# A change to a kernel

A Trainium2 kernel in Tile. Each change is traced through the code before it is run; then its result is given, and at the end why.

## The inputs

From the reference program:

~~~python
D_MODEL = 1024
BATCH = 1
SEQ = 1024
DEPTH = 4
N_MIXERS = 4
EPS = 1e-6
CONV_WIDTH = 1024
CONV_K = 3
FOX_HEADS = 8
FOX_HEAD_DIM = 128
FOX_WIDTH = FOX_HEADS * FOX_HEAD_DIM
Q_BLOCK = 128
GDN_HEADS = 8
GDN_HEAD_DIM = 128
GDN_WIDTH = GDN_HEADS * GDN_HEAD_DIM
GDN_CONV_K = 4
GDN_CHUNK = 64
SWA_HEADS = 16
SWA_KV_HEADS = 4
SWA_GROUP = SWA_HEADS // SWA_KV_HEADS
SWA_HEAD_DIM = 64
SWA_WIDTH = SWA_HEADS * SWA_HEAD_DIM
SWA_KV_WIDTH = SWA_KV_HEADS * SWA_HEAD_DIM
WINDOW = 128
ROPE_THETA = 10000.0
N_CONV_LAYERS = (DEPTH + 3) // 4
N_FOX_LAYERS = (DEPTH + 2) // 4
N_GDN_LAYERS = (DEPTH + 1) // 4
N_SWA_LAYERS = DEPTH // 4
kernel_name = "hybrid_interleaved_mixers"
_drawn_inputs = setup_inputs
def setup_inputs(seed: int = 0) -> dict:
    key = jax.random.key(seed)
    ks = jax.random.split(key, 24)
    f32 = jnp.float32
    D = D_MODEL
    def lin(k, shape):
        return jax.random.normal(k, shape, f32) * (shape[-2] ** -0.5)
    x = jax.random.normal(ks[0], (BATCH, SEQ, D), f32)
    offset = jax.random.randint(ks[1], (BATCH, 1), 0, 1024, dtype=jnp.int32)
    positions = offset + jnp.arange(SEQ, dtype=jnp.int32)[None, :]
    norm_w = 1.0 + 0.1 * jax.random.normal(ks[2], (DEPTH, D), f32)
    final_norm_w = 1.0 + 0.1 * jax.random.normal(ks[3], (D,), f32)
    conv_w_in = lin(ks[4], (N_CONV_LAYERS, D, 4 * CONV_WIDTH))
    conv_w_conv = jax.random.normal(ks[5], (N_CONV_LAYERS, CONV_K, CONV_WIDTH), f32) * (CONV_K ** -0.5)
    conv_w_out = lin(ks[6], (N_CONV_LAYERS, CONV_WIDTH, D))
    fox_w_in = lin(ks[7], (N_FOX_LAYERS, D, 4 * FOX_WIDTH + FOX_HEADS))
    fox_b_f = jax.random.uniform(ks[8], (N_FOX_LAYERS, FOX_HEADS), f32, 1.0, 5.0)
    fox_w_out = lin(ks[9], (N_FOX_LAYERS, FOX_WIDTH, D))
    gdn_w_in = lin(ks[10], (N_GDN_LAYERS, D, 4 * GDN_WIDTH + 2 * GDN_HEADS))
    gdn_w_conv = jax.random.normal(ks[11], (N_GDN_LAYERS, GDN_CONV_K, 3 * GDN_WIDTH), f32) * (GDN_CONV_K ** -0.5)
    gdn_a_log = jnp.log(jax.random.uniform(ks[12], (N_GDN_LAYERS, GDN_HEADS), f32, 1.0, 16.0))
    dt = jnp.exp(jax.random.uniform(ks[13], (N_GDN_LAYERS, GDN_HEADS), f32, math.log(1e-3), math.log(1e-1)))
    gdn_dt_bias = dt + jnp.log(-jnp.expm1(-dt))
    gdn_norm_w = 1.0 + 0.1 * jax.random.normal(ks[14], (N_GDN_LAYERS, GDN_HEAD_DIM), f32)
    gdn_w_out = lin(ks[15], (N_GDN_LAYERS, GDN_WIDTH, D))
    swa_w_in = lin(ks[16], (N_SWA_LAYERS, D, 2 * SWA_WIDTH + 2 * SWA_KV_WIDTH))
    swa_sinks = 0.5 * jax.random.normal(ks[17], (N_SWA_LAYERS, SWA_HEADS), f32)
    swa_w_out = lin(ks[18], (N_SWA_LAYERS, SWA_WIDTH, D))
    return {"x": x, "positions": positions, "norm_w": norm_w, "final_norm_w": final_norm_w,
            "conv_w_in": conv_w_in, "conv_w_conv": conv_w_conv, "conv_w_out": conv_w_out,
            "fox_w_in": fox_w_in, "fox_b_f": fox_b_f, "fox_w_out": fox_w_out,
            "gdn_w_in": gdn_w_in, "gdn_w_conv": gdn_w_conv, "gdn_a_log": gdn_a_log, "gdn_dt_bias": gdn_dt_bias,
            "gdn_norm_w": gdn_norm_w, "gdn_w_out": gdn_w_out,
            "swa_w_in": swa_w_in, "swa_sinks": swa_sinks, "swa_w_out": swa_w_out}
def setup_inputs(seed=0):
    import zlib
    import numpy as np
    out = dict(_drawn_inputs(seed))
    spreads = {}
    factors = {'swa_sinks': 22.402}
    for name, (base, spread) in spreads.items():
        noise = np.random.default_rng([zlib.crc32(name.encode()), seed]).standard_normal(out[name].shape)
        drawn = base * np.exp(spread * noise) if base else spread * noise
        out[name] = __import__('jax').numpy.asarray(drawn.astype(out[name].dtype))
    for name, factor in factors.items():
        out[name] = (out[name] * factor).astype(out[name].dtype)
    return out
~~~

## The kernel

This version passes the check below. Parts that the changes do not touch are left out, as marked.

~~~python
import itertools
import math
from contextlib import ExitStack
import numpy as np
import concourse.bass as bass
import concourse.tile as tile
from concourse import bass_utils, mybir
from concourse.masks import make_identity
from concourse._compat import with_exitstack
F32 = mybir.dt.float32
F32R = mybir.dt.float32r
I32 = mybir.dt.int32
# ... lines 13 to 16 left out
DRAM = bass.MemoryType.DRAM
P = 128
D = 1024
S = 1024
NC_ = D // P
NH = 2
HT = S // NH
EPS = 1e-6
WB = 6
EB = 6
# ... lines 27 to 35 left out
class Core:
    def __init__(self, ctx, tc, a):
# ... lines 38 to 43 left out
        self.wp = ec(tc.tile_pool(name="wp", bufs=1))
        self.wk = ec(tc.tile_pool(name="wk", bufs=1))
        self.small = ec(tc.tile_pool(name="small", bufs=2))
        self.ps = ec(tc.tile_pool(name="ps", bufs=1, space=PSUM))
        self.dram = ec(tc.tile_pool(name="dram", bufs=1, space=DRAM))
        self.hhi = [[self.place("hhi", c, h, F32R) for h in range(NH)] for c in range(NC_)]
        self.hlo = [[self.place("hlo", c, h, F32R) for h in range(NH)] for c in range(NC_)]
        self.Y = [[self.place("y", c, h) for h in range(NH)] for c in range(NC_)]
# ... lines 52 to 62 left out
    def place(self, nm, c, h, dt=F32):
        return self.act.tile([P, HT], dt, name=f"{nm}{c}_{h}")
    def params(self):
# ... lines 66 to 69 left out
        self.pcol, at = {}, 0
        for nm, r in rows:
            src = a[nm].flatten().rearrange("(r p) -> r p", p=P)
            nc.sync.dma_start(out=prow[at:at + r, :], in_=src)
            self.pcol[nm] = at
            at += r
        taps = self.tmp("hf", 2)[:96, :P]
# ... lines 77 to 89 left out
    def col(self, nm, i):
        j = self.pcol[nm] + i
        return self.par[:, j:j + 1]
    def psum(self, tag, bufs=None):
        n = {"pj": 3, "tr": 2}.get(tag, 1) if bufs is None else bufs
        return self.ps.tile([P, 512], F32, name="ps_" + tag, tag=tag, bufs=n)
    def load_w(self, src, cols=P, eng=None, keep=None):
        return [self.load_wk(src[j * 512:(j + 1) * 512, :], cols, eng, None if keep is None else f"{keep}_{j}")
                for j in range(2)]
    def load_wk(self, src, cols, eng=None, keep=None):
        return self.split_w(self.raw_wk(src, cols), cols, eng, keep)
    def raw_wk(self, src, cols):
        raw = self.wp.tile([P, 4, P], F32, name="wraw", bufs=3)
        self.nc.sync.dma_start(out=raw[:, :, :cols], in_=src.rearrange("(c p) n -> p c n", p=P))
        return raw
    def split_w(self, raw, cols, eng=None, keep=None):
        nc = self.nc
        if keep is None:
            hi = self.wp.tile([P, 4, P], F32R, name="whi", bufs=WB)
            lo = self.wp.tile([P, 4, P], F32R, name="wlo", bufs=WB)
        else:
            hi, lo = (self.fin.tile([P, 4, P], F32R, name=f"w{q}{keep}") for q in "hl")
        nc.scalar.copy(hi[:, :, :cols], raw[:, :, :cols])
        (eng or nc.gpsimd).tensor_tensor(lo[:, :, :cols], raw[:, :, :cols], hi[:, :, :cols].bitcast(F32), op=ALU.subtract)
        return hi, lo
    def proj(self, w, half, m=P):
        return finish(self.proj_steps(w, half, m))
    def proj_steps(self, w, half, m=P, ps=None, cs=range(NC_), ts=slice(0, HT)):
        nc = self.nc
        ps = self.psum("pj") if ps is None else ps
        for c in cs:
            hi, lo = w[c // 4]
            hi, lo = hi[:, c % 4, :m], lo[:, c % 4, :m]
            xhi, xlo = self.hhi[c][half][:, ts], self.hlo[c][half][:, ts]
            o = ps[:m, :ts.stop - ts.start]
            nc.tensor.matmul(o, hi, xhi, start=(c == 0), stop=False)
            nc.tensor.matmul(o, hi, xlo, start=False, stop=False)
# ... lines 127 to 151 stand in the diff
            self.nc.sync.dma_start(out=t, in_=src[r * 512:(r + 1) * 512, c0:c0 + P].rearrange("(c p) n -> p c n", p=P))
            return t
        own = lambda: p.tile([P, 4, P], F32, name="wr", bufs=4)
        shared = lambda: self.wp.tile([P, 4, P], F32, name="wraw", bufs=3)
        return [load(own(), 0, a), load(shared(), 1, b), load(own(), 0, b), load(shared(), 1, a)]
    def split_quad(self, p, raws):
        nc = self.nc
        a0, b1, b0, a1 = raws
# ... lines 160 to 163 left out
        nc.vector.tensor_tensor(b0, a0, b0, op=ALU.subtract)
        nc.vector.tensor_tensor(a0, s1, a0, op=ALU.subtract)
# ... lines 166 to 168 left out
        nc.vector.tensor_tensor(a1, a1, a0, op=ALU.subtract)
        yield self.split_w(a1, P)
        yield self.split_w(b1, P)
    def quad_steps(self, p, ws):
        nc = self.nc
        h = lambda cs, half: [(self.hhi[c][half], self.hlo[c][half]) for c in cs]
        lo4, hi4 = range(4), range(4, 8)
        e = lambda: p.tile([P, HT], F32, name="e", bufs=EB)
        def product(ps, x, start, stop):
            whi, wlo = next(ws)
# ... lines 179 to 186 left out
        nc.scalar.copy(p1, X)
        yield None
        Z = self.psum("pj")
        product(Z, self.mix[0], True, True)
        p5 = e()
        nc.scalar.copy(p5, Z)
        yield None
        product(X, self.mix[1], False, True)
        u2 = e()
        nc.scalar.copy(u2, X)
        yield None
        Y = self.psum("pj")
        product(Y, h(hi4, 0), True, True)
        nc.vector.tensor_tensor(p1, Y, p1, op=ALU.add)
        yield 0, p1
        product(X, self.mix[2], False, True)
# ... lines 203 to 209 left out
    def tmp(self, name, bufs=1):
        return self.wk.tile([P, HT], F32, name=name, tag=name, bufs=bufs)
# ... lines 212 to 215 left out
        ps = yield from self.proj_steps(w, half)
        y = self.Y[c][half]
        nc.scalar.activation(y, ps, AF.Tanh, scale=0.5)
        nc.vector.scalar_tensor_tensor(y, y, 1.0, ps, op0=ALU.add, op1=ALU.mult)
    def split_y(self, c, half, eng=None, y=None):
        nc = self.nc
        y = self.Y[c][half] if y is None else y
        nc.scalar.copy(self.hhi[c][half], y)
        (eng or nc.vector).tensor_tensor(self.hlo[c][half], y, self.hhi[c][half].bitcast(F32), op=ALU.subtract)
# ... lines 225 to 231 left out
    def rms_rows(self, rs):
# ... lines 233 to 237 left out
        rb = self.psum("tr")
        nc.tensor.matmul(rb, self.ones, dg[:, :, :], start=True, stop=True)
        return rb
    def norm_half(self, layer, half, rs):
        nc = self.nc
        rb = self.rms_rows(rs)
        for c in range(NC_):
            hf = self.tmp("xr" if c % 2 else "hf", 2)
# ... lines 246 to 248 left out
            eng = nc.gpsimd if c % 2 else nc.vector
            eng.tensor_tensor(self.hlo[c][half], hf, self.hhi[c][half].bitcast(F32), op=ALU.subtract)
    def start(self, layer, wsrc, st):
        nc = self.nc
        x = self.a["x"]
        E = mybir.EngineType
        scratch = itertools.cycle(("t", "e", "e", "e"))
        bufs = {"t": 2, "e": EB}
        xb, raws = [], []
        for b in range(8):
            xb.append(st.tile([P, D], F32, name="xb", bufs=8))
            n = 2 if b == 3 else 1
            for q in range(n):
                qs = slice(q * D // n, (q + 1) * D // n)
                nc.sync.dma_start(out=xb[b][:, qs], in_=x[0, b * P:(b + 1) * P, qs])
            if b == 3:
                prow = self.params()
            for i in {3: (0, 1, 2), 7: (3,)}.get(b, ()) if wsrc else ():
                raws.append(self.raw_wk(wsrc[i // 2][i % 2 * 512:(i % 2 + 1) * 512, :], P))
        self.pre = []
        ssqs, rss, pts = [], [], [{}, {}]
        def stats(half, b, qs, q):
            src = xb[half * 4 + b][:, qs]
            jk = st.tile([P, D], mybir.dt.bfloat16, name="e", bufs=EB)[:, qs]
            ssq = ssqs[half][:, b, q:q + 1]
            if q:
                nc.vector.tensor_tensor_reduce(jk, src, src, 1.0, 0.0, ALU.mult, ALU.add, ssq)
            else:
                nc.scalar.activation(jk, src, AF.Square, accum_out=ssq)
        def turn(half, b, c):
            pt = pts[half][c]
            nc.tensor.transpose(pt[:, b * P:(b + 1) * P], xb[half * 4 + b][:, c * P:(c + 1) * P], self.ident)
        def arrive(half, c):
            if c >= NC_:
# ... lines 283 to 287 left out
            nc.scalar.copy(self.Y[c][half], pts[half][c])
        with self.tc.manual_schedule(engines={E.PE, E.Activation, E.DVE}):
            for half in range(NH):
                ssqs.append(self.small.tile([P, 4, 2], F32, name="ssq"))
            for c, t in enumerate(("sc", "sc", "ov", "pj", "pj", "pj")):
                pts[0][c] = self.psum(t, {"sc": 2}.get(t))
            for b in range(4):
                for q in range(2):
                    stats(0, b, slice(q * 512, (q + 1) * 512), q)
                for c in pts[0]:
                    turn(0, b, c)
            sm = self.small.tile([P, 4], F32, name="sm")
            nc.vector.tensor_tensor(sm, ssqs[0][:, :, 0], ssqs[0][:, :, 1], op=ALU.add)
            rs = self.rstd_from(sm, 4)
# ... lines 302 to 308 stand in the diff
            self.pre.append([self.split_w(raw, P) for raw in raws[2:3]])
            for half in range(NH):
# ... lines 311 to 318 stand in the diff
                        arrive(half, c + (2 if half else AHEAD))
                        lows.append((c, hf))
                    if c:
                        e, hf = lows.pop(0)
                        nc.vector.tensor_tensor(self.hlo[e][half], hf, self.hhi[e][half].bitcast(F32), op=ALU.subtract)
                    if half == 0 and c in (1, 2, 3, 4):
                        stats(1, c - 1, slice(0, D), 0)
                    if half == 0 and c == 4:
                        self.pre[1] += [self.split_w(raw, P) for raw in raws[3:]]
                    if half == 0 and c == 5:
                        rs = self.rstd_from(ssqs[1][:, :, 0], 4)
                    if half == 0 and c == 7:
                        rb = self.rms_rows(rs)
                        self.rb.append(rb)
# ... lines 333 to 335 left out
    def residual(self, c):
        for half in range(NH):
            self.nc.sync.dma_start(out=self.xd[c][half], in_=self.Y[c][half])
    def out_half(self, half, wload, nxt):
        nc = self.nc
        last = nxt is None
        acc = self.tmp("acc")
        ots = {}
        early = []
        for fo in range(0 if half else 3):
            w = wload(fo)
            early.append((w, (yield from self.proj_steps(w, half, cs=range(NC_ - 1)))))
        if early:
            yield 0
        for fo in range(NC_):
            xr = self.tmp("xr", 2)
            nc.sync.dma_start(out=xr, in_=self.xd[fo][half])
            if early:
                w, ps = early.pop(0)
                ps = yield from self.proj_steps(w, half, ps=ps, cs=(NC_ - 1,))
            else:
                w = wload(fo, fo if last and fo > 5 else None)
                if last and fo > 5:
                    self.kept[fo] = w
                ps = yield from self.proj_steps(w, half)
            y = self.Y[fo][half]
            nc.vector.tensor_tensor(y, ps, xr, op=ALU.add)
            if not last:
                nc.sync.dma_start(out=self.xd[fo][half], in_=y)
            if fo == 0:
                nc.scalar.activation(acc, y, AF.Square)
            else:
                sq = self.tmp("hf", 2)
# ... lines 369 to 383 left out
    def out_last(self, wload):
# ... lines 385 to 388 left out
        for qr in range(2):
            ts = slice(qr * 256, (qr + 1) * 256)
            bs = range(2 * qr, 2 * qr + 2)
            acc = self.tmp("acc")[:, 0:256]
            order = [6, 7, 4, 5, 0, 1, 2, 3]
            for i, fo in enumerate(order):
                xr = self.tmp("xr", 2)[:, 0:256]
# ... lines 396 to 399 left out
                ps = yield from self.proj_steps(w[fo], 1, ts=ts)
                if ends:
                    ends.pop(0)()
                y = self.Y[fo][1][:, ts]
                nc.vector.tensor_tensor(y, ps[:, 0:256], xr, op=ALU.add)
                if i == 0:
                    nc.scalar.activation(acc, y, AF.Square)
                else:
                    sq = self.tmp("hf", 2)[:, 0:256]
                    nc.scalar.activation(sq, y, AF.Square)
                    nc.vector.tensor_tensor(acc, acc, sq, op=ALU.add)
                nc.scalar.mul(y, y, self.col("final_norm_w", fo))
# ... lines 412 to 414 left out
            ends.append(lambda acc=acc, rs=rs: rs.append(self.stats(acc, 2)))
            ends.append(lambda bs=bs, rs=rs: self.rows_late(ots, 1, bs, 0, rs[0]))
        for e in ends:
            e()
    def stats(self, acc, n):
        st = self.psum("ov")
        for b in range(n):
            self.nc.tensor.transpose(st[:, b * P:(b + 1) * P], acc[:, b * P:(b + 1) * P], self.ident)
        ss = self.small.tile([P, 4], F32, name="ss")[:, 0:n]
        self.nc.vector.tensor_reduce(ss, st[:, 0:n * P].rearrange("p (b k) -> p b k", k=P), axis=AX.X, op=ALU.add)
        return self.rstd_from(ss, n)
    def rows_early(self, ots, half, bs, q):
        for b in bs:
            ots[b] = self.fin.tile([P, D], F32, name="ot", bufs=6)
            pt = self.out_rows(half, b, q)
            (self.nc.scalar.copy if b % 2 else self.nc.vector.tensor_copy)(ots[b][:, q * 512:(q + 1) * 512], pt)
    def rows_late(self, ots, half, bs, q, rs):
        nc = self.nc
        pts = [self.out_rows(half, b, q) for b in bs]
        for x in (1 - q, q):
            for i, b in enumerate(bs):
# ... lines 436 to 438 left out
                src = pts[i] if x == q else o
                if b % 2:
                    nc.scalar.mul(o, src, r)
                else:
                    nc.vector.tensor_scalar(o, src, r, None, op0=ALU.mult)
                nc.sync.dma_start(out=self.a["out"][0, t0:t0 + P, x * 512:(x + 1) * 512], in_=o)
    def out_rows(self, half, b, q):
        pt = self.psum("tr") if b % 2 else self.psum("sc", 2)
        for c in range(4):
            self.nc.tensor.transpose(pt[:, c * P:(c + 1) * P], self.Y[q * 4 + c][half][:, b * P:(b + 1) * P], self.ident)
        return pt
# ... lines 450 to 470 stand in the diff
            t = p.tile([P, HT], F32, name="t", bufs=2)
            nc.scalar.mul(t, u[:, h * HT:(h + 1) * HT], taps[0])
            nc.vector.scalar_tensor_tensor(t, u[:, 1 + h * HT:1 + (h + 1) * HT], taps[1], t, op0=ALU.mult, op1=ALU.add)
            nc.vector.scalar_tensor_tensor(t, u[:, 2 + h * HT:2 + (h + 1) * HT], taps[2], t, op0=ALU.mult, op1=ALU.add)
            return t, ins
        def new_u():
# ... lines 477 to 510 stand in the diff
            for n, (f, q) in enumerate(quads):
                more = n + 1 < len(quads)
                if more:
                    (ca, cb), c0 = columns(*quads[n + 1])
                    raws = k.raw_quad(p, w_in, ca + c0, cb + c0)
                    nxt = k.split_quad(p, raws)
                if not q:
                    u, cs, ts = new_u(), {}, {}
                def operands():
                    if ready:
                        yield ready.pop(0)
                    yield from ws
                for j, got in enumerate(k.quad_steps(p, operands())):
                    if got is not None:
                        o, t = got
                        h = o % 2
                        if q == 0:
                            if o < 2:
                                cs[h] = t
                            else:
                                cs[2 + h] = t
# ... lines 532 to 538 stand in the diff
                            nc.vector.tensor_tensor(ts[h], ts[h], t, op=ALU.mult)
                        else:
                            sz = t if o == 3 else p.tile([P, HT], F32, name="e", bufs=EB)
                            nc.scalar.activation(sz, t, AF.Silu)
                            cs[h] = sz
                    if not more:
# ... lines 545 to 554 stand in the diff
                if more:
                    ws, ready = nxt, [next(nxt)]
            k.split_y(7, 0)
            for g in range(4):
                k.hhi[g][1], k.hlo[g][1] = (k.place(nm, g, 1, F32R) for nm in ("hhi", "hlo"))
            for g in range(NC_):
                k.split_y(g, 1)
    yield
def layer_fox(k, out):
    nc = k.nc
    w_in = k.a["fox_w_in"][0]
    sc = 1.0 / math.sqrt(128.0)
    wload = lambda j, hd: k.load_w(w_in[:, j * 1024 + hd * P:j * 1024 + (hd + 1) * P])
    with k.tc.tile_pool(name="fx", bufs=1) as p:
        def keys(w, h):
# ... lines 570 to 572 left out
            nc.scalar.copy(hi, ps)
            nc.vector.tensor_tensor(lo, ps, hi.bitcast(F32), op=ALU.subtract)
            return hi, lo
        def queries(w, h):
# ... lines 577 to 580 left out
            nc.vector.scalar_tensor_tensor(lo, ps, -sc, hi.bitcast(F32), op0=ALU.mult, op1=ALU.subtract)
            return hi, lo
        def wvalues(hd):
            w = []
            c0 = 2048 + hd * P
            for j in range(4):
                rows = w_in[j * 256:(j + 1) * 256, :].rearrange("(c p) n -> p c n", p=P)
                if hd:
                    raw = k.wp.tile([P, 2, 256], F32, name="wraw", bufs=3)
                    hi = k.wp.tile([P, 2, 256], F32R, name="whi", bufs=WB)
                    lo = k.wp.tile([P, 2, 256], F32R, name="wlo", bufs=WB)
                else:
                    flat = lambda nm, dt, bufs: p.tile([P, 528], dt, name=nm, bufs=bufs).rearrange("p (c n) -> p c n", n=264)
# ... lines 594 to 597 left out
                nc.sync.dma_start(out=raw[:, :, 0:256], in_=rows[:, :, c0:c0 + 256])
                nc.scalar.copy(hi, raw)
                nc.gpsimd.tensor_tensor(lo, raw, hi.bitcast(F32), op=ALU.subtract)
                w.append((hi, lo))
            return w
        def values(w, b, fl):
            n = 256 if fl is None else 264
# ... lines 605 to 624 left out
        fl, ab, pre = g64("fl"), g64("fab"), g64("fpre")
# ... lines 626 to 649 left out
        for hd in range(8):
# ... lines 651 to 675 left out
            for j in range(4):
# ... lines 677 to 681 left out
                for kk in range(j + 1):
                    pt = k.psum("tr")
                    lastk = kk == j
                    at = 0
                    offs = []
                    for kb in (2 * kk, 2 * kk + 1):
                        off = at
                        for qi in range(2):
                            if kb > 2 * j + qi:
                                continue
                            src = pq[qi][kb // 4][:, (kb % 4) * P:(kb % 4 + 1) * P]
# ... lines 693 to 710 left out
def fox_probs(k, p, i, qs, ks, c_b, c_m):
    nc = k.nc
    qhi, qlo = qs[i // 4]
    qsl = slice((i % 4) * P, (i % 4 + 1) * P)
# ... lines 715 to 721 left out
    for k0 in range(0, n, HT):
        w = min(HT, n - k0)
        khi, klo = ks[k0 // HT]
        ps = k.psum("sc", 2)
# ... lines 726 to 749 left out
def rope_tables(k, p=None):
    nc = k.nc
    tabs = [[k.dram.tile([P, HT], F32, name=f"tab{j}_{h}") for h in range(NH)] for j in range(2)]
# ... lines 753 to 759 left out
    for h in range(NH):
        pi = k.tmp("acc").bitcast(I32)
        nc.sync.dma_start(out=pi, in_=k.a["positions"][0, h * HT:(h + 1) * HT].partition_broadcast(P))
        an = k.tmp("xr", 2)
        nc.vector.tensor_copy(an, pi)
        nc.vector.tensor_scalar(an, an, frq[:, 0:1], None, op0=ALU.mult)
        nn = k.tmp("hf", 2)
# ... lines 767 to 770 left out
        s1 = k.tmp("xr", 2)
# ... lines 772 to 780 left out
def layer_swa(k, out):
    nc = k.nc
    w_in = k.a["swa_w_in"][0]
    with k.tc.tile_pool(name="sw", bufs=1) as p:
        tab = [[p.tile([P, HT], F32, name=f"rt{j}_{h}") for h in range(NH)] for j in range(2)]
        for h in range(NH):
# ... lines 787 to 795 left out
        nc.gpsimd.affine_select(out=band[:, P:], in_=band[:, P:], pattern=[[-1, P]], compare_op=ALU.is_ge,
                                fill=1e30, base=0, channel_multiplier=1)
        def rope(w, h, scale):
            ps = yield from k.proj_steps(w, h)
            a = p.tile([P, HT], F32, name="ra", bufs=2)
            if scale == 1.0:
# ... lines 802 to 808 stand in the diff
            nc.vector.tensor_tensor(b, b, tab[1][h], op=ALU.mult)
            nc.vector.tensor_tensor(a, a, b, op=ALU.add)
            return a
        vv = [p.tile([P, 4, P], F32R, name=f"vv{b}") for b in range(8)]
        def values(half):
            for b in range(4 * half, 4 * half + 4):
                ps = k.psum("pj")[:, :256]
                tok = slice((b % 4) * P, (b % 4 + 1) * P)
                for c in range(NC_):
# ... lines 818 to 821 left out
                    nc.tensor.matmul(ps, xlo, hi, start=False, stop=(c == NC_ - 1))
                pv4 = ps.rearrange("p (v d) -> p v d", d=64)
                nc.scalar.mul(vv[b][:, :, 0:64], pv4, 0.5)
                nc.vector.scalar_tensor_tensor(vv[b][:, :, 64:128], pv4, 0.5, vv[b][:, :, 0:64].bitcast(F32),
                                               op0=ALU.mult, op1=ALU.subtract)
        def keys(w, h):
            ka[h] = yield from rope(w, h, 1.0)
# ... lines 829 to 841 stand in the diff
            a = yield from rope(w, h, -0.125)
            pair = []
            for u in range(2):
                q = p.tile([P, HT], F32R, name="qst", bufs=4)
                src = slice(u * 64, u * 64 + 64)
                hs = slice(odd * 64, odd * 64 + 64)
                ls = slice(64 - odd * 64, 128 - odd * 64)
                nc.scalar.copy(q[hs, :], a[src, :])
# ... lines 850 to 856 stand in the diff
                pair.append(q)
            qs[g, h] = pair
        wload = lambda c0: k.load_w(w_in[:, c0:c0 + P])
        ka, kk, qs, wz = {}, {}, {}, {}
        def window(g):
# ... lines 862 to 884 left out
        for h in range(NH):
# ... lines 886 to 889 left out
        for j in range(4):
            raw = k.wp.tile([P, 2, 256], F32, name="wraw", bufs=3)
            nc.sync.dma_start(out=raw, in_=w_in[j * 256:(j + 1) * 256, 1280:1536].rearrange("(c p) n -> p c n", p=P))
            hi = k.wp.tile([P, 2, 256], F32R, name="whi", bufs=WB)
            lo = k.wp.tile([P, 2, 256], F32R, name="wlo", bufs=WB)
            nc.scalar.copy(hi, raw)
            nc.gpsimd.tensor_tensor(lo, raw, hi.bitcast(F32), op=ALU.subtract)
            wv.append((hi, lo))
        for h in range(NH):
# ... lines 899 to 902 left out
        with k.tc.manual_schedule(engines={mybir.EngineType.PE}):
            blks = {}
            def stage(n):
                if n in blks and next(blks[n], None) == "end":
                    del blks[n]
            def slot(fill, units):
                bud[0] += units
                while bud[0] > 0:
                    if fill is out and held[0]:
                        bud[0] = 0
                        return
                    c = next(fill, None)
                    if not c:
                        held[0], bud[0] = c == 0, 0
                        return c is None
                    bud[0] -= c
            bud, held = [0], [False]
            for n in range(64 + 4):
# ... lines 921 to 927 left out
                for s in range(3):
# ... lines 929 to 931 left out
                    if 52 <= n < 59 and s == 1:
                        k.split_y(n - 52, 0, nc.gpsimd)
                    if s == 2:
                        stage(n - 4)
                        if n == 63:
                            k.split_y(7, 0)
# ... lines 938 to 940 left out
                    elif g == 7:
                        if slot(fill, 85):
                            fill = out
                    elif n < 66:
                        slot(out, 64)
            with k.tc.issue_after(k.mark.ins):
                for c in range(8):
                    k.split_y(c, 1)
# ... lines 949 to 955 stand in the diff
    ps = k.psum("sc", 2).rearrange("p (u n) -> p u n", u=2)
    lg = p.tile([P, HT], F32, name="lg", bufs=3).rearrange("p (u n) -> p u n", u=2)
    st = k.small.tile([P, 4, 2], F32, name="st", bufs=6)
    runs = []
    for kb in kbs:
        if runs and runs[-1][0] == kb // 4:
            runs[-1][2] += P
        else:
            runs.append([kb // 4, (kb % 4) * P, P])
    for u in range(2):
        at = 0
# ... lines 967 to 973 stand in the diff
        nc.vector.tensor_tensor_reduce(lg[:, u, :n], ps[:, u, :n], band[:, 2 * P - n:], 1.0, sk[:, 1, hd:hd + 1],
                                       ALU.add, ALU.min, st[:, 0, u:u + 1])
    for u in range(2):
        nc.scalar.activation(lg[:, u, :n], lg[:, u, :n], AF.Exp, bias=st[:, 0, u:u + 1], scale=-1.0,
                             accum_out=st[:, 1, u:u + 1])
    nc.vector.tensor_tensor(st[:, 2, :], st[:, 0, :], sk[:, 0, 2 * g:2 * g + 2], op=ALU.add)
    nc.scalar.activation(st[:, 2, :], st[:, 2, :], AF.Exp)
    nc.vector.tensor_tensor(st[:, 2, :], st[:, 2, :], st[:, 1, :], op=ALU.add)
    nc.vector.reciprocal(st[:, 3, :], st[:, 2, :])
    nc.gpsimd.tensor_tensor(lg[:, :, :n], lg[:, :, :n], st[:, 3, :].unsqueeze(2).broadcast_to([P, 2, n]), op=ALU.mult)
# ... lines 984 to 988 left out
    hi = p.tile([P, HT], F32R, name="phi", bufs=2)
    lo = p.tile([P, HT], F32R, name="plo", bufs=2)
    nc.scalar.copy(hi[:, :2 * n], pt[:, :2 * n])
    nc.vector.tensor_tensor(lo[:, :2 * n], pt[:, :2 * n], hi[:, :2 * n].bitcast(F32), op=ALU.subtract)
    yield
    ov = k.psum("ov")
    for j, kb in enumerate(kbs):
        for x in (hi, lo):
            nc.tensor.matmul(ov[:, :256], vv[kb][:, kv, :], x[:, j * 256:(j + 1) * 256],
                             start=(j == 0 and x is hi), stop=(j == len(kbs) - 1 and x is lo))
    o = p.tile([P, P], F32, name="o", bufs=3)
    nc.scalar.copy(o[0:64, 0:P], ov[64:128, 0:P])
    k.mark = nc.scalar.copy(o[64:128, 0:P], ov[0:64, P:2 * P])
# ... lines 1002 to 1004 left out
    y = k.Y[g][i // 4][:, qsl]
    nc.vector.tensor_tensor(y, y, o[:, 0:P], op=ALU.mult)
    yield "end"
class Gdn:
    def __init__(self, k, p):
        self.k, self.p = k, p
        nc = self.nc = k.nc
        self.w_in = k.a["gdn_w_in"][0]
        dt = lambda nm: [[k.dram.tile([P, HT], F32, name=f"{nm}{hd}_{h}") for h in range(NH)] for hd in range(8)]
        self.kT_d, self.kd_d, self.E_d = dt("gkT"), dt("gkd"), dt("gE")
        self.LT_d = [[k.dram.tile([4 * 129, P], F32, name=f"gLT{hd}_{h}") for h in range(NH)] for hd in range(8)]
        self.T_d = [[k.dram.tile([P, 32 * 32], F32, name=f"gT{b}_{t}") for t in range(2)] for b in range(2)]
        self.won = p.tile([P, 1], F32, name="won")
        nc.vector.tensor_scalar(self.won, k.col("gdn_norm_w", 0), 0.5, None, op0=ALU.mult)
        self.halo = {}
    def gate_setup(self):
        k, p, nc = self.k, self.p, self.nc
        self.wg = k.load_w(self.w_in[:, 4096:4112], 16)
# ... lines 1023 to 1036 left out
    def gates(self):
# ... lines 1038 to 1040 left out
        for h in range(NH):
            ps = yield from k.proj_steps(self.wg, h, 16)
            lg.append(p.tile([P, HT], F32, name="cv", bufs=2)[0:16])
# ... lines 1044 to 1049 left out
        tmp = p.tile([P, 8, 8, 8], F32, name="qT", bufs=2)
# ... lines 1051 to 1068 left out
        ps = k.psum("tr")
# ... lines 1070 to 1080 left out
        for i, src in enumerate((G, eg)):
# ... lines 1082 to 1087 left out
    def col(self, q, hd, h):
        return self.cols[:, q, hd, h * 4:(h + 1) * 4]
# ... lines 1090 to 1093 left out
    def conv_steps(self, w, grp, h, name, bufs, cut=False):
        k, p, nc = self.k, self.p, self.nc
        ps = yield from k.proj_steps(w, h)
# ... lines 1097 to 1107 left out
        for j, eng in ((2, nc.vector), (1, nc.vector), (0, nc.vector)):
# ... lines 1109 to 1130 left out
    def decay(self, hd, h):
        p, nc = self.p, self.nc
        b4 = lambda t: t.rearrange("p (c d) -> p c d", d=P)
        hs = slice(h * HT, (h + 1) * HT)
# ... lines 1135 to 1140 left out
        for c in range(4):
            cs = slice(c * P, (c + 1) * P)
# ... lines 1143 to 1145 left out
    def keys(self, hd, h, w):
# ... lines 1147 to 1181 left out
        for c in range(4):
            cs = slice(c * P, (c + 1) * P)
# ... lines 1184 to 1192 left out
    def blocks(self, hd, h):
        if hd % 4 == 0 and h == 0:
            self.U = self.p.tile([P, 32, 32], F32, name="sU", bufs=2)
        at = (hd % 4) * 32 + h * 16
        src = self.LT_d[hd][h]
# ... lines 1198 to 1224 left out
        for _ in range(n):
            if next(self.sol[b], 0) == 0:
                break
    def loads(self, hd, h):
# ... lines 1229 to 1236 left out
        for q in range(4):
            qs = slice(32 * q, 32 * q + 32)
            src = [self.T_d[hd // 4][t][base:base + 16, :].rearrange("(c q) (r n) -> q r c n", q=4, n=32)[q] for t in range(2)]
# ... lines 1240 to 1248 left out
        ps = k.psum("pj")
# ... lines 1250 to 1268 left out
        lo, up = slice(0, 64), slice(64, 128)
# ... lines 1270 to 1282 left out
    def prepare(self, hd, h):
        k, p, nc = self.k, self.p, self.nc
        hs = slice(h * HT, (h + 1) * HT)
# ... lines 1286 to 1309 left out
        v = yield from mixed(self.conv_steps(self.w[2], 16 + hd, h, "cv", 2), 0, 2)
# ... lines 1311 to 1320 left out
        for c in range(4):
            cs = slice(c * P, (c + 1) * P)
# ... lines 1323 to 1342 left out
    def scan(self, hd, h):
        k, p, nc = self.k, self.p, self.nc
        kT, TT, qd, sq, QK, vb = self.prep.pop((hd, h))
        st = self.st if h else None
        so = p.tile([P, 4], F32, name="so", bufs=2)
        late = []
        for c in range(4):
            cs = slice(c * P, (c + 1) * P)
# ... lines 1351 to 1395 left out
            st = sn
            yield MORE[2]
        self.st = st
# ... lines 1399 to 1416 left out
def layer_gdn(k, out):
    with k.tc.tile_pool(name="gd", bufs=1) as p:
# ... lines 1419 to 1430 left out
            hi = p.tile([P, 4, P], F32R, name="cv", bufs=2)
# ... lines 1432 to 1435 left out
        raws = []
# ... lines 1437 to 1449 left out
        half = gate(1, 0)
        for _ in range(BEFORE_STATS + BEFORE_NORM + AFTER_NORM - 8):
# ... lines 1452 to 1460 left out
        with k.tc.manual_schedule(engines={E_.PE}):
# ... lines 1462 to 1564 left out
def hybrid(ctx, tc, layers, *aps):
    a = dict(zip(_INS + ["rope_cols", "out"], aps))
    k = Core(ctx, tc, a)
    if layers[0] != 0:
        with tc.tile_pool(name="st", bufs=1) as p:
# ... lines 1570 to 1572 left out
    if 3 in layers and 0 not in layers:
        with tc.tile_pool(name="rt", bufs=1) as p:
            rope_tables(k, p)
    outs, body = [], []
    for i, l in enumerate(layers):
        last = i == len(layers) - 1
# ... lines 1579 to 1587 left out
        with tc.manual_schedule(engines={mybir.EngineType.PE}):
# ... lines 1589 to 1598 left out
    half = 32
# ... lines 1600 to 1602 left out
def kernel(**inputs):
# ... lines 1604 to 1607 left out
    for name in _INS:
        arr = np.ascontiguousarray(inputs[name])
        arrays[f"in_{name}_dram"] = arr
        args.append(nc.dram_tensor(f"in_{name}_dram", arr.shape, mybir.dt.from_np(arr.dtype), kind="ExternalInput").ap())
    cols = rope_cols()
    arrays["rope_cols_dram"] = cols
    args.append(nc.dram_tensor("rope_cols_dram", cols.shape, F32, kind="ExternalInput").ap())
    for i, (shape, dtype) in enumerate(_OUTS):
        args.append(nc.dram_tensor(f"out_{i}_dram", shape, mybir.dt.from_np(np.dtype(dtype)), kind="ExternalOutput").ap())
# ... lines 1617 to 1620 left out
~~~

## The check

Each version is built for the chip and then run in the instruction-level simulator with its race detector on. The run must end, and the outputs must be finite and agree with the reference within bounds. A version can fail by a data race, a semaphore race, a deadlock, NaN or inf, wrong values, a read of memory that it has not written, or a refusal by the build. The simulator fills memory that was never written with NaN and refuses most reads of bytes that still belong to an earlier tile. Tile gives a tile its slot at its first write; tiles of one tag take their slots in the order in which the code first writes them, while other ready work may be reordered; a deadlock over slots is found when the kernel is built.

## Change 1, to the kernel above

~~~diff
--- before.py
+++ after.py
@@ -127,25 +127,42 @@
             nc.tensor.matmul(o, lo, xhi, start=False, stop=(c == NC_ - 1))
             yield 64
         return ps
-    def mixtures(self, p, layer, i):
+    def mixtures(self, p, layer):
         nc = self.nc
-        f = {}
-        for c, half in ((i, 0), (i, 1), (i + 4, 1), (i + 4, 0)):
-            f[c, half] = p.tile([P, HT], F32, name="e", bufs=EB)
-            nc.vector.scalar_tensor_tensor(f[c, half], self.Y[c][half], self.col("norm_w", layer * NC_ + c), self.rb[half],
+        self.mix = [[], [], [], []]
+        m0 = []
+        def first_half(c, t):
+            nc.vector.scalar_tensor_tensor(t, self.Y[c][0], self.col("norm_w", layer * NC_ + c), self.rb[0],
                                            op0=ALU.mult, op1=ALU.mult)
+            return t
+        def keep(m, t, hi, lo):
+            nc.scalar.copy(hi, t)
+            nc.vector.tensor_tensor(lo, t, hi.bitcast(F32), op=ALU.subtract)
+            self.mix[m].append((hi, lo))
+        def wide():
+            w = p.tile([P, D], F32R, name="xb", bufs=8)
+            return w[:, 0:HT], w[:, HT:D]
+        for i in range(4):
+            t = first_half(i, self.tmp("xr" if i % 2 else "hf", 2))
+            nc.vector.tensor_tensor(t, self.last[i], t, op=ALU.subtract)
+            m0.append(t)
+            keep(0, t, *(self.place("y", i, half, F32R) for half in range(NH)))
+            yield
+        for i in range(4):
+            h10 = first_half(i + 4, p.tile([P, HT], F32, name="e", bufs=EB))
+            nc.vector.tensor_tensor(m0[i], self.last[i + 4], m0[i], op=ALU.subtract)
+            keep(1, m0[i], *(self.place("y", i + 4, half, F32R) for half in range(NH)))
+            yield
+            nc.vector.tensor_tensor(h10, h10, m0[i], op=ALU.subtract)
+            keep(3, h10, *wide())
+            yield
+        m2 = []
+        for i in range(4):
+            m2.append(self.tmp("xr" if i % 2 else "hf", 2))
+            nc.vector.tensor_tensor(m2[i], self.last[i + 4], self.last[i], op=ALU.subtract)
         yield
-        h00, h01, h10, h11 = f[i, 0], f[i, 1], f[i + 4, 0], f[i + 4, 1]
-        wide = [p.tile([P, D], F32R, name="xb", bufs=8) for _ in range(2)]
-        homes = [tuple(self.place("y", c, half, F32R) for half in range(NH)) for c in (i + 4, i)]
-        homes += [(w[:, 0:HT], w[:, HT:D]) for w in wide]
-        for j, (out, a, b) in enumerate(((h00, h01, h00), (h01, h11, h01), (h11, h11, h00), (h10, h10, h11))):
-            m = (0, 2, 1, 3)[j]
-            nc.gpsimd.tensor_tensor(out, a, b, op=ALU.subtract)
-            hi, lo = homes[m]
-            nc.scalar.copy(hi, out)
-            nc.vector.tensor_tensor(lo, out, hi.bitcast(F32), op=ALU.subtract)
-            self.mix[m].append((hi, lo))
+        for i in range(4):
+            keep(2, m2[i], *wide())
             yield
     def raw_quad(self, p, src, a, b):
         def load(t, r, c0):
@@ -302,7 +319,7 @@
             self.param_columns(*prow)
             arrive(0, 0)
             rb = self.rms_rows(rs)
-            self.rb = [rb]
+            self.rb, self.last = [rb], {}
             self.pre = [[self.split_w(raw, P, nc.vector) for raw in raws[:2]]]
             for c in range(1, AHEAD):
                 arrive(0, c)
@@ -311,8 +328,13 @@
                 lows = []
                 for c in range(NC_ + 1):
                     if c < NC_:
-                        nm = next(scratch)
-                        hf = st.tile([P, HT], F32, name=nm, bufs=bufs[nm])
+                        if half:
+                            if c % 2 == 0:
+                                wide = st.tile([P, D], F32, name="xb", bufs=8)
+                            hf = self.last[c] = wide[:, c % 2 * HT:(c % 2 + 1) * HT]
+                        else:
+                            nm = next(scratch)
+                            hf = st.tile([P, HT], F32, name=nm, bufs=bufs[nm])
                         nc.vector.scalar_tensor_tensor(
                             hf, self.Y[c][half], self.col("norm_w", layer * NC_ + c), rb, op0=ALU.mult, op1=ALU.mult)
                         nc.scalar.copy(self.hhi[c][half], hf)
@@ -450,21 +472,20 @@
 def layer_conv(k, out):
     nc = k.nc
     w_in = k.a["conv_w_in"][0]
-    yd = [k.dram.tile([P, HT], F32, name=f"yd{c}") for c in range(NC_)]
+    yd = [[k.dram.tile([P, HT], F32, name=f"yd{c}_{h}") for c in range(NC_ - 1)] for h in range(NH)]
     with k.tc.tile_pool(name="cv", bufs=2) as p:
         k.start(0, [w_in[:, j * 1024:j * 1024 + P] for j in (1, 2)], p)
-        k.mix = [[], [], [], []]
         homes = {}
         def finish_y(f, h, a, b):
             if f == 7:
                 y = k.Y[f][h] = k.place("y", f, h)
-            elif h:
+            elif h or f == 0:
                 y = a
             else:
                 y = homes[f] = k.place("hlo" if f > 3 else "hhi", f % 4, 1)
             nc.vector.tensor_tensor(y, a, b, op=ALU.mult)
-            if h and f < 7:
-                nc.sync.dma_start(out=yd[f], in_=y)
+            if y is a:
+                nc.sync.dma_start(out=yd[h][f], in_=y)
         def gated(f, h, v, cc, u):
             taps = [k.col("conv_w_conv", j * NC_ + f) for j in range(3)]
             ins = nc.vector.tensor_tensor(u[:, 2 + h * HT:2 + (h + 1) * HT], v, cc, op=ALU.mult)
@@ -477,34 +498,34 @@
             u = p.tile([P, S + 2], F32, name="u", bufs=1)
             nc.vector.memset(u[:, 0:2], 0.0)
             return u
-        w = {}
-        for n, off in (("c", 1), ("v", 2), ("b", 0), ("z", 3)):
-            c0 = off * 1024
-            w[n] = k.pre.pop(0) if k.pre else k.load_w(w_in[:, c0:c0 + P])
-        raws = k.raw_quad(p, w_in, 1024 + P, 2048 + P)
         for c in (0, 4, 1, 5, 2, 6, 3, 7):
             k.residual(c)
-        u, ts = new_u(), []
-        mixing = itertools.chain(*(k.mixtures(p, 0, i) for i in range(4)))
+        mixing = k.mixtures(p, 0)
         mix = lambda n: [next(mixing, None) for _ in range(n)]
-        for h in range(2):
-            ps = k.proj(w["c"], h)
-            cs = p.tile([P, HT], F32, name="e", bufs=EB)
-            nc.scalar.copy(cs, ps)
-            t, _ = gated(0, h, k.proj(w["v"], h), cs, u)
-            ts.append(t)
-            ps = k.proj(w["b"], h)
-            nc.vector.tensor_tensor(t, ps, t, op=ALU.mult)
-            if h:
-                mix(10)
-        mix(10)
-        with k.tc.manual_schedule(engines={mybir.EngineType.PE}):
+        for f in range(2):
+            w = {}
+            for n, off in (("c", 1), ("v", 2), ("b", 0), ("z", 3)):
+                c0 = off * 1024 + f * P
+                w[n] = k.pre.pop(0) if k.pre else k.load_w(w_in[:, c0:c0 + P])
+            u = new_u()
             for h in range(2):
+                ps = k.proj(w["c"], h)
+                cs = p.tile([P, HT], F32, name="e", bufs=EB)
+                nc.scalar.copy(cs, ps)
+                t, _ = gated(f, h, k.proj(w["v"], h), cs, u)
+                mix(f)
+                ps = k.proj(w["b"], h)
+                nc.vector.tensor_tensor(t, ps, t, op=ALU.mult)
+                mix(2 * f + h)
                 ps = k.proj(w["z"], h)
                 sz = p.tile([P, HT], F32, name="e", bufs=EB)
                 nc.scalar.activation(sz, ps, AF.Silu)
-                finish_y(0, h, ts[h], sz)
-            quads = [(f, q) for f in range(1, NC_) for q in range(2)]
+                finish_y(f, h, t, sz)
+                mix(2 * f + 2 * h)
+        mix(20)
+        raws = k.raw_quad(p, w_in, 1024 + 2 * P, 2048 + 2 * P)
+        with k.tc.manual_schedule(engines={mybir.EngineType.PE}):
+            quads = [(f, q) for f in range(2, NC_) for q in range(2)]
             columns = lambda f, q: ((0, 3072) if q else (1024, 2048), f * P)
             ws = k.split_quad(p, raws)
             ready = [next(ws)]
@@ -532,7 +553,7 @@
                             if o == 2:
                                 for g in range(2):
                                     ts[g], ins = gated(f, g, cs[2 + g], cs[g], u)
-                                    if f == 2 and g == 0:
+                                    if f == 3 and g == 0:
                                         with k.tc.issue_after(ins.ins):
                                             rope_tables(k)
                         elif o < 2:
@@ -545,10 +566,11 @@
                         if j == 2:
                             for g in range(7):
                                 k.Y[g] = [k.place("y", g, h) for h in range(NH)]
-                                nc.sync.dma_start(out=k.Y[g][1], in_=yd[g])
+                                nc.sync.dma_start(out=k.Y[g][1], in_=yd[1][g])
+                            nc.sync.dma_start(out=k.Y[0][0], in_=yd[0][0])
                         if j == 3:
-                            for g in range(7):
-                                k.split_y(g, 0, y=homes[g])
+                            for g in (1, 2, 3, 4, 5, 6, 0):
+                                k.split_y(g, 0, y=homes.get(g))
                 if q:
                     for h in (1, 0):
                         finish_y(f, h, ts[h], cs[h])
@@ -802,7 +824,7 @@
                 nc.scalar.copy(a, ps)
             else:
                 nc.scalar.mul(a, ps, scale)
-            b = p.tile([P, HT], F32, name="rb", bufs=1)
+            b = k.tmp("acc")
             for d0, s0 in ((0, 32), (32, 0), (64, 96), (96, 64)):
                 nc.sync.dma_start(out=b[d0:d0 + 32, :], in_=a[s0:s0 + 32, :])
             nc.gpsimd.tensor_tensor(a, a, tab[0][h], op=ALU.mult)
@@ -829,13 +851,14 @@
         def split_keys(m, h):
             a = ka.pop(h)
             kh = [p.tile([P, HT], F32R, name=f"kh{v}_{h}") for v in range(2)]
-            kl = p.tile([P, HT], F32R, name=f"kl_{h}")
+            kl = [p.tile([P, HT], F32R, name=f"kl{v}_{h}") for v in range(2)]
             for u in range(2):
                 src = slice(u * 64, u * 64 + 64)
-                for o in range(2):
-                    eng = nc.scalar.copy if o else nc.vector.tensor_copy
-                    eng(kh[u][o * 64:o * 64 + 64, :], a[src, :])
-                nc.vector.tensor_tensor(kl[src, :], a[src, :], kh[u][src, :].bitcast(F32), op=ALU.subtract)
+                oth = slice(64 - u * 64, 128 - u * 64)
+                nc.vector.tensor_copy(kh[u][src, :], a[src, :])
+                nc.scalar.copy(kh[u][oth, :], a[src, :])
+                nc.vector.tensor_tensor(kl[u][src, :], a[src, :], kh[u][src, :].bitcast(F32), op=ALU.subtract)
+                nc.scalar.copy(kl[u][oth, :], kl[u][src, :].bitcast(F32))
             kk[m, h] = kh, kl
         def queries(w, g, h):
             odd = g // 2 % 2
@@ -850,7 +873,7 @@
                 if u == odd:
                     hsrc = q[hs, :]
                 else:
-                    hr = p.tile([P, HT], F32R, name="hr", bufs=1)
+                    hr = k.wk.tile([P, HT], F32R, name="hf", tag="hf", bufs=2)
                     nc.vector.tensor_copy(hr[src, :], a[src, :])
                     hsrc = hr[src, :]
                 nc.vector.tensor_tensor(q[ls, :], a[src, :], hsrc.bitcast(F32), op=ALU.subtract)
@@ -949,7 +972,6 @@
 def swa_block(k, p, g, i, q, kk, vv, sk, band):
     nc = k.nc
     kv = g // 2
-    hs = slice((kv % 2) * 64, (kv % 2) * 64 + 64)
     qsl = slice((i % 4) * P, (i % 4 + 1) * P)
     kbs = [i - 1, i] if i else [0]
     n = len(kbs) * P
@@ -967,7 +989,7 @@
         for h, k0, w in runs:
             kh, kl = kk[g // 4, h]
             nc.tensor.matmul(ps[:, u, at:at + w], q[u][:, qsl], kh[kv % 2][:, k0:k0 + w], start=True, stop=False)
-            nc.tensor.matmul(ps[:, u, at:at + w], q[u][hs, qsl], kl[hs, k0:k0 + w], start=False, stop=True)
+            nc.tensor.matmul(ps[:, u, at:at + w], q[u][:, qsl], kl[kv % 2][:, k0:k0 + w], start=False, stop=True)
             at += w
     for u in range(2):
         hd = 2 * g + u
~~~

### Trace

1. Hunks in order.
- `mixtures`: one generator for all four `i`; reads `self.Y[c][0]`, `self.rb[0]`, `self.last`; `m0` and `m2` use `wk` tags "hf"/"xr" (bufs 2); homes in "y" tags and "xb" (bufs 8); subtractions move to VectorE.
- `start`: `self.last = {}`.
- `start`: for half 1, `hf` is one half of a new [P, D] F32 "xb" tile.
- `layer_conv` head: `yd[h][f]` is 2×7; f=0 goes to DRAM for both halves.
- Prologue: f=0 and 1 by plain `proj`, with `mix(n)` between; quads start at f=2.
- `rope_tables` moves to f=3.
- Last quad: reload of `Y[0][0]`; `split_y` order 1..6, 0.
- `rope`: `b` uses tag "acc" (bufs 1).
- `split_keys`: `kl` becomes two tiles, both partition halves filled.
- `queries`: `hr` uses `wk` tag "hf".
- `swa_block`: `hs` dropped; the second score matmul contracts 128 partitions.

2. Are there enough "xb" slots in `start`? `xb[0..7]` fill all 8. `xb[0..3]` are read by `stats(0, ...)` and `turn(0, b, c)`; every half-0 `arrive` is issued by `arrive(half, c + AHEAD)` inside the half-0 loop. Half 1 writes wide tiles at c=0, 2, 4, 6: four tiles, into the four slots of `xb[0..3]`. Their last readers precede the writes in the VectorE, ScalarE and PE order. The body of `arrive` is left out.

3. Are there enough "xb" slots in `mixtures`? `last` holds 4 slots. `keep(3, h10, *wide())` takes four more, from `xb[4..7]`, free once `start` ends: 8 live. The `m2` loop reads `last[i+4]` and `last[i]` for all i before any `keep(2, ...)`; these are the last reads of `last`. The four `wide()` tiles of `keep(2)` then take those slots, and the count stays at 8.

4. Do "hf" and "xr" overflow? `m0[0]`, `m0[2]` take both "hf" slots, `m0[1]`, `m0[3]` both "xr" slots. `m0[i]` is last read by `h10 = h10 - m0[i]` in the second loop. `m2` is written only after that loop, so each slot is free. Between, the plain `proj`, `gated` and `finish_y` lines use "e", "t", "u", not these tags. `m2` is released by `keep(2)` before `rope_tables` at f=3.

5. Do the mixtures match the old ones? Old: mix0 = h01−h00; mix2 = h11−h01; mix1 = h11−mix0; mix3 = h10−mix1. New: `last[i] - t` = h01−h00; `m0[i] = last[i+4] - m0[i]` = mix1; `h10 - m0[i]` = mix3; `last[i+4] - last[i]` = mix2. All four agree, and each list is appended in order i=0..3. `last[c]` is `Y[c][1]*norm_w*rb`, formed in `start` with the half-1 `rb`.

6. Is any "y" home taken while its old tile is needed? `keep(0)` places y{i}_0 and y{i}_1; old `Y[i][0]` was read by `first_half(i)` one line earlier, old `Y[i][1]` by `start` and `residual`, both issued earlier. `keep(1)` places y{i+4} after `first_half(i + 4, ...)` has read it. No later line reads the old `Y`.

7. Do the `mix` calls finish the generator? Yields: 4 + 8 + 1 + 4 = 17. Calls: f0h0 0+0+0; f0h1 0+1+2 = 3; f1h0 1+2+2 = 5; f1h1 1+3+4 = 8; total 16. `mix(20)` runs the last `keep(2)`. `h10` lives across one yield; with `cs` and `sz` at most three "e" tiles are live against EB = 6. `rb[0]` sits in tag "tr", 2 slots, untouched by `proj`, which uses "pj".

8. Can `finish_y` block? f=0 writes `y = a` in place and stores `yd[h][0]`. f=1, h=0 places "hhi1_1" while the old `hhi[1][1]` is still to be read by the f=1, h=1 projections c, v, b, z. The write needs the slot, so it must follow those matmuls. This region lies before `manual_schedule`, so Tile may move other ready work ahead. Do those projections depend on the pending write? It holds `t`(1,0) and `sz`. "t" has 2 slots: `t`(0,1) is freed by its `yd` DMA, so `t`(1,1) gets a slot. "e": `sz`(1,0) is pinned, five slots remain for `cs`, `h10`, `sz`(1,1). PSUM "pj" is drained by a copy, multiplies and a Silu that do not need the write. `w` of f=1: eight "whi" tiles against WB = 6; z's pair needs c's pair freed, which the h=1 c projection does without needing z. With PE unpinned here, z(h=0) can run after c(h=1); `cs`(h=1) needs only an "e" slot. First writes in "pj" follow code order, though: z(h=0)'s psum is first written before c(h=1)'s psum.

9. That order is followed now. For f=1, `k.pre` is empty, so c, v, b, z come from `load_w`: whi tiles c0, c1, v0, v1, b0, b1, z0, z1 in that order, 6 slots. z0 needs a slot; all six are held by c, v, b, each read again at h=1, provided no older tile matters. The code order of "pj" first writes is c0h, v0h, b0h, z0h, then c1h. The first matmul of z(h=0) writes its psum and reads `whi` z0. z0 waits for the release of a c, v or b tile, whose last reader is an h=1 projection. That projection's psum tile is first written after z(h=0)'s. The cycle closes: z(h=0) → whi z0 slot → c(h=1) matmuls → "pj" order → z(h=0).

10. Does f=0 meet the same cycle earlier? `k.pre` holds c and v from `split_w(raw, P)` with `keep=None`, also tags "whi"/"wlo" with WB = 6; b and z add four more, eight in all. The passing code ran c, v, b for both halves, then z in a second loop, so z's tiles could follow c(h=1). The new loop moves z inside the `h` loop, so f=0 already has the cycle of step 9. Six slots against eight tiles live across h=0.

11. Remaining places. At the last quad, `Y[0][0]` is placed, then loaded from `yd[0][0]`, written at f=0; `homes.get(0)` is None, so `split_y` reads it. `homes` covers 1..6. `rope`'s `b` is fully written by four 32-row DMAs; it shares "acc" with `out_half`, interleaved by lines left out. `hr` puts an F32R tile in "hf", same 2 KiB. In `split_keys` both halves of `kh[u]` and `kl[u]` are written; `q` holds hi and lo halves, so the new matmul adds lo·lo, a small exact term. SBUF: +4 KiB for `kl`, −4 KiB for "rb" and "hr".

12. Weighing. The mixtures, "xb" and "y" slots and the SWA operands check out. The eight weight tiles under `bufs=WB`, all needed within h=0 and six of them again in h=1, form a slot cycle with the "pj" write order that holds on every schedule. A deadlock found when the kernel is built is the forecast.

Verdict before the run: it deadlocks (chance of passing: 7 in 100).

### Result

The version deadlocked.

~~~text
DeadlockException: Deadlock detected!
Tile u_764 (needed by I-765, InstMemset from kernel.py::499) is waiting for a slot of tag 'u' (without tag= or offset=, a tile's tag is its name) of pool 'cv' (bufs=1); all of that tag's slots are held by u_469.
Tile wr_1224 (needed by I-1225, InstDMACopy from kernel.py::169) is waiting for a slot of tag 'wr' (without tag= or offset=, a tile's tag is its name) of pool 'cv' (bufs=4); all of that tag's slots are held by wr_1061, wr_1065, wr_1075, wr_1079.
Tile acc_1538 (needed by I-1539, InstDMACopy from kernel.py::784) is waiting for a slot of tag 'acc' (without tag= or offset=, a tile's tag is its name) of pool 'wk' (bufs=1); all of that tag's slots are held by acc_1518.
Tile whi_459 (needed by I-461, InstTensorCopy from kernel.py::112) is waiting for a slot of tag 'whi' (without tag= or offset=, a tile's tag is its name) of pool 'wp' (bufs=6); all of that tag's slots are held by whi_271, whi_275, whi_284, whi_327, whi_447, whi_453.
Tile wraw_722 (needed by I-723, InstDMACopy from kernel.py::103) is waiting for a slot of tag 'wraw' (without tag= or offset=, a tile's tag is its name) of pool 'wp' (bufs=3); all of that tag's slots are held by wraw_457, wraw_463, wraw_716.
Tile y4_0_859 (needed by I-861, InstTensorCopy from kernel.py::139) is waiting for a slot of tag 'y4_0' (without tag= or offset=, a tile's tag is its name) of pool 'act' (bufs=1); all of that tag's slots are held by y4_0_115.
Tile y5_0_899 (needed by I-901, InstTensorCopy from kernel.py::139) is waiting for a slot of tag 'y5_0' (without tag= or offset=, a tile's tag is its name) of pool 'act' (bufs=1); all of that tag's slots are held by y5_0_117.
Tile y6_0_967 (needed by I-969, InstTensorCopy from kernel.py::139) is waiting for a slot of tag 'y6_0' (without tag= or offset=, a tile's tag is its name) of pool 'act' (bufs=1); all of that tag's slots are held by y6_0_119.
[cut]
~~~

## Trying a fix

Step 10 already found this fault. In the message `whi_459`, z's first tile of f=0, waits on `whi_271`, `whi_275`, `whi_284`, `whi_327` (c, v) and `whi_447`, `whi_453` (b). A repair must put z after c, v and b of both halves.

~~~diff
--- before.py
+++ after.py
@@ -508,5 +508,5 @@
                 c0 = off * 1024 + f * P
                 w[n] = k.pre.pop(0) if k.pre else k.load_w(w_in[:, c0:c0 + P])
-            u = new_u()
+            u, ts = new_u(), []
             for h in range(2):
                 ps = k.proj(w["c"], h)
@@ -517,9 +517,11 @@
                 ps = k.proj(w["b"], h)
                 nc.vector.tensor_tensor(t, ps, t, op=ALU.mult)
+                ts.append(t)
                 mix(2 * f + h)
+            for h in (1, 0):
                 ps = k.proj(w["z"], h)
                 sz = p.tile([P, HT], F32, name="e", bufs=EB)
                 nc.scalar.activation(sz, ps, AF.Silu)
-                finish_y(f, h, t, sz)
+                finish_y(f, h, ts[h], sz)
                 mix(2 * f + 2 * h)
         mix(20)
~~~

The two z tiles of each f can now take c's slots after `c(h=1)`, so six slots suffice. Two `t` tiles stay live, which `bufs=2` allows; the `mix` calls still total 16. Taking h=1 first puts z's last read of the old `hhi[1][1]` before the write to its home. The main risk is a hidden slot fault in the sliding-window layer, where `b` now shares "acc" with `out_half` across left-out lines. Chance of passing: 66 in 100.

The patched version passed the check.

The run confirms that z in its own loop removes the slot cycle, so the patch cures the fault; it was not run on a chip. "A repair must put z after c, v and b of both halves" is too strong: z after c of h=1 frees the two slots it needs. The patch gives up z's place inside the first `h` loop. The order `(1, 0)` was not tested alone and is not proven necessary.

## Why change 1 failed

By the check's rule, tiles of one tag are first written in code order, so a projection's first matmul, which writes its PSUM tile, cannot wait for a slot that is freed only by a projection whose PSUM tile comes later in "pj". The printed part of the message does not show that "pj" edge; it follows from the code and the rule. Before the change, z's own second loop protected the same eight tiles. In the changed order the waits cannot be met on any schedule.

On a chip. The build stops while the instructions are being ordered, so no program exists and nothing reaches a chip.

The trace in hindsight. Steps 9 and 10 decided it; the message places the cycle at f=0, as step 10 said.

False steps:
- Step 2, "every half-0 `arrive` is issued ... inside the half-0 loop": `arrive(0, 0)` and `for c in range(1, AHEAD)` run before it.
- Step 6, "one line earlier": the subtraction and `m0.append(t)` stand between `first_half(i)` and `keep(0)`; the order it relies on still holds.
- Step 8, "z(h=0) can run after c(h=1)": the "pj" write order forbids it; step 8's own last sentence and step 9 corrected this.
- Step 12, "six of them again in h=1": all eight are read again, z's two included.

The counts of step 7 (17 yields, 16 calls) hold, and the patched version keeps both. Step 2 rested on the left-out body of `arrive`, step 11 on the left-out interleaving around "acc"; the patched version passed with both unchanged. It also passed with the "hhi1_1" home of step 8, but with z taken at h=1 first, so the traced order of those two stays untested.

To carry over. When a change merges loops so that more weight tiles are read in each trip, count the tiles of the tag that stay live across trips against its `bufs`. If they exceed it, check that the reader that frees a slot, where it writes a PSUM tile of the same tag as the projection that needs the slot, writes that tile earlier in code order.
